# A change to a kernel

A Trainium2 kernel in raw Bass. Each change is traced through the code before it is run; then its result is given, and at the end why.

## The inputs

From the reference program:

~~~python
D_MODEL = 1024
BATCH = 1
SEQ = 256
DEPTH = 2
NSA_HEADS = 8
NSA_KV_GROUPS = 2
NSA_HPG = NSA_HEADS // NSA_KV_GROUPS
NSA_HEAD_DIM = 64
NSA_WIDTH = NSA_HEADS * NSA_HEAD_DIM
NSA_KV_WIDTH = NSA_KV_GROUPS * NSA_HEAD_DIM
NSA_N_KV = 6
CMP_BLOCK = 32
CMP_STRIDE = 16
SEL_BLOCK = 64
SEL_TOP_N = 16
WINDOW = 512
NSA_QBLOCK = 64
POOL_WINDOWS = (2, 4, 8, 16)
POOL_GROUPS = len(POOL_WINDOWS)
POOL_WIDTH = D_MODEL - NSA_WIDTH
POOL_GROUP_DIM = POOL_WIDTH // POOL_GROUPS
A_IN = NSA_WIDTH + NSA_N_KV * NSA_KV_WIDTH + 3 * NSA_HEADS + POOL_WIDTH
GLA_HEADS = 4
GLA_KEY_WIDTH = D_MODEL // 2
GLA_VAL_WIDTH = D_MODEL
GLA_DK = GLA_KEY_WIDTH // GLA_HEADS
GLA_DV = GLA_VAL_WIDTH // GLA_HEADS
GLA_GATE_RANK = 16
GLA_TAU = 16.0
GLA_CHUNK = 64
C_IN = 2 * GLA_KEY_WIDTH + 2 * GLA_VAL_WIDTH + GLA_GATE_RANK
D_FF = 4 * D_MODEL
N_EVEN = (DEPTH + 1) // 2
N_ODD = DEPTH // 2
ALPHA = (2 * DEPTH) ** 0.25
BETA = (8 * DEPTH) ** -0.25
LN_EPS = 1e-5
MASK_VALUE = -1e30
DEPTH_2 = 1
def setup_inputs(seed=0):
    out = dict(first_inputs(seed))
    for name, value in second_inputs(seed + 1).items():
        if name != "x":
            out[name + "_2"] = value
    return out
def setup_inputs(seed=0):
    import zlib
    import numpy as np
    out = dict(_drawn_inputs(seed))
    spreads = {}
    factors = {'a_cmp_pos': 8.0,
     'a_cmp_b1': 21.903,
     'c_gate_b': 5.487,
     'dn_norm_g_2': 2.846,
     'sgu_ln_g_2': 6.026,
     'sgu_ln_b_2': 37.303,
     'spatial_b_2': 2.9,
     'router_group_b_2': 6.204,
     'router_expert_b_2': 32.968,
     'ln2_b_2': 2.858}
    for name, (base, spread) in spreads.items():
        noise = np.random.default_rng([zlib.crc32(name.encode()), seed]).standard_normal(out[name].shape)
        drawn = base * np.exp(spread * noise) if base else spread * noise
        out[name] = __import__('jax').numpy.asarray(drawn.astype(out[name].dtype))
    for name, factor in factors.items():
        out[name] = (out[name] * factor).astype(out[name].dtype)
    return out
~~~

## The kernel

This version passes the check below. Parts that the changes do not touch are left out, as marked.

~~~python
from contextlib import ExitStack
import concourse.bass as bass
from concourse import mybir
ALU = mybir.AluOpType
ACT = mybir.ActivationFunctionType
AX = mybir.AxisListType
F32 = mybir.dt.float32
BF16 = mybir.dt.bfloat16
F32R = mybir.dt.float32r
P = 128
T = 256
TT = T // P
D = 1024
KT = D // P
BANK = 512
PIECE = 2048
# ... lines 17 to 28 left out
GROUPS = 4
PER_GROUP = NEXP // GROUPS
SLOT_TILES = GROUPS + 1
# ... lines 32 to 35 left out
def build(nc, A, out):
    def bc(ap, shape):
        return ap.broadcast_to(shape)
    with ExitStack() as ctx:
        def sb(name, shape, dt=F32):
            return ctx.enter_context(nc.sbuf_tensor(name, shape, dt))
        sems = {}
        def S(name):
            if name not in sems:
                sems[name] = ctx.enter_context(nc.semaphore(name))
            return sems[name]
        PS = ctx.enter_context(nc.psum_tensor("PS", [P, 8, BANK], F32))
# ... lines 48 to 72 left out
        NARROW_PARTS = (slice(0, 320), slice(320, 448))
# ... lines 74 to 80 left out
        slot_no = sb("slot_no", [P, SLOT_TILES * P])
# ... lines 82 to 87 left out
        first = sb("first", [P, 1], mybir.dt.int32)
# ... lines 89 to 136 left out
        a_S = carve(5664, 3, BANK)
        a_T = carve(7200, 3, BANK)
# ... lines 139 to 148 left out
        a_ps = carve(14240, 2, BANK)
        n_v = carve(13400, KT, T)
        f_h = carve(0, 4, BANK)
# ... lines 152 to 178 left out
        s_rn = carve(DB + 6156, 4 * BANK)
# ... lines 180 to 189 left out
        e_P = expert[:, 8192:9472].rearrange("p (t n) -> p t n", t=TT)
# ... lines 191 to 193 left out
        e_PT = expert[:, 12288:13568].rearrange("p (s n) -> p s n", s=SLOT_TILES)
        e_cl = expert[:, 13568:13584].rearrange("p (t a e) -> p t a e", t=TT, a=2)
# ... lines 196 to 199 left out
        e_c = carve(14816, SLOT_TILES, PER_GROUP)
        e_of = carve(14836, 4, GROUPS)
        r_hi, r_lo = (t[:].rearrange("p k n -> p (k n)").rearrange("p (t n) -> p t n", t=TT) for t in (o_hi, o_lo))
        e_hi, e_lo = (t[:, 0:TT] for t in (o_hi, o_lo))
# ... lines 204 to 206 left out
        def cols(pre, src, c0, n, first=0):
            for i in range(n):
                c = c0 + W * i
                chunks.append(((pre, first + i), [((0, P), src[:, c:c + W].rearrange("(k p) n -> p k n", p=P), (KT, W))]))
        def paired(pre, src, c0, n, first=0):
            for i in range(n):
                c, r = c0 + 2 * W * (i // 2), D // 2 * (i % 2)
                chunks.append(((pre, first + i), [((0, P), src[r:r + D // 2, c:c + 2 * W].rearrange("(k p) n -> p k n", p=P), (KT // 2, 2 * W))]))
        def rowsof(pre, src, r0, n, first=0):
            for i in range(n):
                r = r0 + W * i
                chunks.append(((pre, first + i), [((0, P), src[r:r + W, :].rearrange("(k p) n -> p k n", p=P), (2, D))]))
# ... lines 219 to 263 left out
        for e in range(NEXP):
            for h in range(2):
                ks = [(KT // 2 * h, KT // 2)] if (e, h) != (0, 0) else [(0, 2), (2, 2)]
                chunks.append((("gu", 2 * e + h), [(what, (e, k0), (kn, W)) for k0, kn in ks for what in ("gate", "up")]))
# ... lines 268 to 278 left out
        def parity(e, s):
            return s if s < TT else e % 2
# ... lines 281 to 284 left out
        def out_bank(t, half):
            return ((6, 7), (0, 2))[t][half]
# ... lines 287 to 289 left out
        first_expert = [name[0] for name, _ in chunks].index("gu")
# ... lines 291 to 294 left out
        before = []
# ... lines 296 to 301 left out
        for n, (name, parts) in enumerate(chunks):
            count[slots[n]] += 32 if name == ("gu", 0) else 16 * len(parts)
# ... lines 304 to 312 left out
        use, used = {}, [0] * 8
# ... lines 314 to 317 left out
        def claim(pe, name, bank):
            n = used[bank]
            used[bank] += 1
            use[name] = bank, n
            if n:
                pe.wait_ge(S(f"evac{bank}"), n)
            return PS[:, bank, :]
        def close(ins, name, chunk=None):
            bank, n = use[name]
            ins.then_inc(S(f"full{bank}"), 1)
            pieces_for[name] = reached[0]
            filled_by[name] = len(filled)
            if chunk is not None:
                release[chunk] = f"full{bank}", n + 1
        def full(eng, name):
            bank, n = use[name]
            eng.wait_ge(S(f"full{bank}"), n + 1)
            return PS[:, bank, :]
        def evacuated(ins, name):
            ins.then_inc(S(f"evac{use[name][0]}"), 1)
        def read_out(eng, name):
            bank, n = use[name]
# ... lines 340 to 346 left out
        def _(pe):
# ... lines 348 to 367 left out
            def high_products(out, w, x, token, first):
                for i in range(2):
                    a, b = (x[i], w) if token else (w, x[i])
                    mm(out, a, b, start=first and i == 0, stop=False, skip_group_check=True)
            def low_product(out, w, x, token, last):
                a, b = (x[0], w) if token else (w, x[0])
                return mm(out, a, b, start=False, stop=last, skip_group_check=True)
            def products(out, a_hi, a_lo, b_hi, b_lo, first, last):
                mm(out, a_hi, b_hi, start=first, stop=False, skip_group_check=True)
                mm(out, a_hi, b_lo, start=False, stop=False, skip_group_check=True)
                return mm(out, a_lo, b_hi, start=False, stop=last, skip_group_check=True)
            def by_feature(chunk, a_hi=x_hi, a_lo=x_lo, lo=0, hi=8, ready=None):
                n = take_high(chunk)
                wh, wl = colview(w_hi, n), colview(w_lo, n)
                ps = claim(pe, chunk, nxt(lo, hi))
                for m in range(2):
                    for k in range(KT):
                        if m == 0 and k % 2 == 0 and ready is not None:
                            read_out(pe, ready[k // 2])
                        c, o = slice(m * P, (m + 1) * P), slice(m * T, (m + 1) * T)
                        high_products(ps[:, o], wh[:, k, c], (a_hi[:, k, :], a_lo[:, k, :]), False, (m, k) == (0, 0))
                take_low(chunk)
                for m in range(2):
                    for k in range(KT):
                        c, o = slice(m * P, (m + 1) * P), slice(m * T, (m + 1) * T)
                        ins = low_product(ps[:, o], wl[:, k, c], (a_hi[:, k, :],), False, k == KT - 1)
                close(ins, chunk, chunk)
            def by_feature_twice(chunk, banks):
                n = take_high(chunk)
                wh, wl = colview(w_hi, n), colview(w_lo, n)
                turn[0] += 1
                names = [(chunk, m) for m in range(2)]
                for m in range(2):
                    ps = claim(pe, names[m], banks[m])
                    for k in range(KT):
                        mm(ps, wh[:, k, m * P:(m + 1) * P], x_both[:, :, k, :], start=k == 0, stop=False, skip_group_check=True)
                take_low(chunk)
                for m in range(2):
                    for k in range(KT):
                        ins = low_product(PS[:, banks[m], 0:T], wl[:, k, m * P:(m + 1) * P], (x_hi[:, k, :],), False, k == KT - 1)
                    close(ins, names[m], chunk if m else None)
            def very_first(chunk, lo, ready):
                n, reached[0] = part[chunk] % PARTS, part[chunk] + 1
                wh, wl = colview(w_hi, n), colview(w_lo, n)
                ps = claim(pe, chunk, nxt(lo, 8))
                for half in range(2):
                    ks = range(KT // 2 * half, KT // 2 * (half + 1))
                    pe.wait_ge(S("hi_split" if half else "first_hi"), 1)
                    for x_ in (x_hi, x_lo):
                        for m in range(2):
                            for k in ks:
# ... lines 419 to 423 left out
                                c, o = slice(m * P, (m + 1) * P), slice(m * T, (m + 1) * T)
                                mm(ps[:, o], wh[:, k, c], x_[:, k, :], start=x_ is x_hi and (m, k) == (0, 0), stop=False, skip_group_check=True)
                    pe.wait_ge(S("pieces_split" if half else "first_lo"), 1)
                    for m in range(2):
                        for k in ks:
                            c, o = slice(m * P, (m + 1) * P), slice(m * T, (m + 1) * T)
                            ins = low_product(ps[:, o], wl[:, k, c], (x_hi[:, k, :],), False, k == KT - 1)
                close(ins, chunk, chunk)
            def triples(chunk, bank, token=False):
                n = take_high(chunk)
                wh, wl = colview(w_hi, n), colview(w_lo, n)
                ps = claim(pe, chunk, bank)
                issued = 0
                for low in range(2):
                    if low:
                        take_low(chunk)
                    w_ = wl if low else wh
                    for m in range(2):
                        for k in range(KT):
                            c, o = slice(m * P, (m + 1) * P), slice(m * T, (m + 1) * T)
                            for i, x_ in enumerate((x_hi,) if low else (x_hi, x_lo)):
                                a, b = (x_[:, k, c], w_[:, k, :]) if token else (w_[:, k, c], x_[:, k, :])
                                ins = mm(ps[:, o], a, b, start=(low, m, k, i) == (0, 0, 0, 0), stop=bool(low) and k == KT - 1, skip_group_check=True)
# ... lines 447 to 452 left out
            def with_norm(chunk, bank, l):
                n = take(chunk)
                wh, wl = colview(w_hi, n), colview(w_lo, n)
                ps = claim(pe, chunk, bank)
                def high(m, b):
# ... lines 458 to 462 left out
                    for k in range(4 * b, 4 * b + 4):
                        if direct and k == 4 * b + 2:
                            pe.wait_ge(S("x_hi_vector"), 3 * l + 2 * m + b + (m == 0))
                        for i, w in enumerate((wh, wl)):
                            mm(ps[:, m * T:(m + 1) * T], x_hi[:, k, m * P:(m + 1) * P], w[:, k, :],
                               start=(m, k, i) == (0, 0, 0), stop=False, skip_group_check=True)
                def low(m, b):
                    pe.wait_ge(S("x_split"), 4 * (l + 1) + 2 * m + b + 1)
                    for k in range(4 * b, 4 * b + 4):
                        ins = mm(ps[:, m * T:(m + 1) * T], x_lo[:, k, m * P:(m + 1) * P], wh[:, k, :],
                                 start=False, stop=k == KT - 1, skip_group_check=True)
# ... lines 474 to 484 left out
            def pair_with_norm(pre, i, l):
# ... lines 486 to 488 left out
                def part(t, b, x_, w, first=False, last=False):
                    for k in range(KT // 2):
                        if x_ is x_hi and k == 2 and (t, b) != (0, 1):
                            pe.wait_ge(S("x_hi_vector"), 3 * l + 2 * t + b + (t == 0))
                        ins = mm(ps[t], x_[:, KT // 2 * b + k, t * P:(t + 1) * P], w[:, k, :], start=first and k == 0,
                                 stop=last and k == KT // 2 - 1, skip_group_check=True)
# ... lines 495 to 503 left out
                wh, wl = (w[:, n, :].rearrange("p (k n) -> p k n", k=KT // 2) for w in (w_hi, w_lo))
                rounded(0, 0)
                part(0, 0, x_hi, wh, first=True)
                part(0, 0, x_hi, wl)
                low(0, 0, wh)
# ... lines 509 to 515 left out
                part(1, 0, x_hi, wh, first=True)
                part(1, 0, x_hi, wl)
                spent(low(1, 0, wh), names[0])
# ... lines 519 to 522 left out
                for t in range(TT):
                    close(part(t, 1, x_hi, wl_, last=True), names[t], names[1] if t else None)
                    filled.append(names[t])
            def pair(pre, i, banks):
                names, ps, issued = ((pre, i), (pre, i + 1)), [None, None], 0
                for half in range(2):
                    n = take_high(names[half])
                    wh, wl = (w[:, n, :].rearrange("p (k n) -> p k n", k=KT // 2) for w in (w_hi, w_lo))
                    for j in range(2):
                        if half == 0:
                            ps[j] = claim(pe, names[j], banks[j])
                        for low in range(2):
                            if low and j == 0:
                                take_low(names[half])
                            for m in range(2):
                                c, o = slice((2 * j + m) * P, (2 * j + m + 1) * P), slice(m * T, (m + 1) * T)
                                for k in range(KT // 2):
                                    last = k == KT // 2 - 1
                                    for h, x_ in enumerate((x_hi,) if low else (x_hi, x_lo)):
                                        ins = mm(ps[j][:, o], (wl if low else wh)[:, k, c], x_[:, KT // 2 * half + k, :],
                                                 start=(half, low, m, k, h) == (0, 0, 0, 0, 0), stop=(half, low) == (1, 1) and last, skip_group_check=True)
                                        issued += 1
                                        if (low, m) == (1, 1) and last:
# ... lines 546 to 552 left out
            def token_pair(pre, i, banks, a_hi=x_hi, a_lo=x_lo, ready=None):
                names, ps, issued = ((pre, i), (pre, i + 1)), [None, None], 0
                for half in range(2):
                    n = take_high(names[half])
                    wh, wl = (w[:, n, :].rearrange("p (k n) -> p k n", k=KT // 2) for w in (w_hi, w_lo))
                    for j in range(2):
                        if half == 0:
                            ps[j] = claim(pe, names[j], banks[j])
                        c = slice(j * P, (j + 1) * P)
                        for low in range(2):
                            if low and j == 0:
                                take_low(names[half])
                            for k in range(KT // 2):
                                if (low, j) == (0, 0) and k % 2 == 0 and ready is not None:
                                    read_out(pe, ready[(KT // 2 * half + k) // 2])
                                last = low == 1 and k == KT // 2 - 1
                                for h, a_ in enumerate((a_hi,) if low else (a_hi, a_lo)):
                                    ins = mm(ps[j], a_[:, KT // 2 * half + k, c], (wl if low else wh)[:, k, :],
                                             start=(half, low, k, h) == (0, 0, 0, 0), stop=half == 1 and last, skip_group_check=True)
                                    issued += 1
                                    if last:
# ... lines 574 to 587 left out
            def by_token(chunk, lo=0, hi=8):
                n = take_high(chunk)
                wh, wl = colview(w_hi, n), colview(w_lo, n)
                ps = claim(pe, chunk, nxt(lo, hi))
                for t in range(TT):
                    for k in range(KT):
                        c = slice(t * P, (t + 1) * P)
                        high_products(ps[:, t * W:(t + 1) * W], wh[:, k, :], (x_hi[:, k, c], x_lo[:, k, c]), True, (t, k) == (0, 0))
                take_low(chunk)
                for t in range(TT):
                    for k in range(KT):
                        c = slice(t * P, (t + 1) * P)
                        ins = low_product(ps[:, t * W:(t + 1) * W], wl[:, k, :], (x_hi[:, k, c],), True, k == KT - 1)
                close(ins, chunk, chunk)
            def row_products(n, k0, t, half, first, last):
                wh, wl = rowview(w_hi, n), rowview(w_lo, n)
                for k in range(2):
                    c, b = slice(t * P, (t + 1) * P), slice(half * BANK, (half + 1) * BANK)
                    ins = products(PS[:, 2 * t + half, :], o_hi[:, k0 + k, c], o_lo[:, k0 + k, c], wh[:, k, b], wl[:, k, b],
                                   first and k == 0, last and k == 1)
                return ins
            def by_rows(chunk, k0, pre, first):
                n = take_high(chunk)
                wh, wl = rowview(w_hi, n), rowview(w_lo, n)
                for low in range(2):
                    if low:
                        take_low(chunk)
                    for t in range(TT):
                        for half in range(2):
                            if first and not low:
                                claim(pe, (pre, t, half), 2 * t + half)
                            for k in range(2):
                                c, b, out = slice(t * P, (t + 1) * P), slice(half * BANK, (half + 1) * BANK), PS[:, 2 * t + half, :]
                                if low:
                                    ins = low_product(out, wl[:, k, b], (o_hi[:, k0 + k, c],), True, False)
                                else:
                                    high_products(out, wh[:, k, b], (o_hi[:, k0 + k, c], o_lo[:, k0 + k, c]), True, first and k == 0)
# ... lines 625 to 655 left out
            def with_x(ps, name):
                pe.wait_ge(S("narrow_split"), 1 if name == "wga" else 2)
                o, n = NARROW[name]
                for k in range(KT):
                    c = slice(o + k * n, o + k * n + ps.shape[0])
                    ins = products(ps, n_hi[:, c], n_lo[:, c], x_hi[:, k, :], x_lo[:, k, :], k == 0, k == KT - 1)
# ... lines 662 to 724 left out
                            spent(ins, ("sout", i))
                    close(ins, ("m4", 1, half), ("sout", 3) if half else None)
            def gathered(out, r, k, slots, first):
                for t in range(TT):
                    ins = mm(out, r[:, t, k * P:(k + 1) * P], e_P[:, t, slots], start=first and t == 0, stop=t == TT - 1, skip_group_check=True)
                return ins
            def gate_up(e, half):
                if (e, half) == (0, 0):
                    n = part[("gu", 0)] % PARTS
                    pe.wait_ge(S("first_high"), 1)
                else:
                    n = take_high(("gu", 2 * e + half))
                wh, wl = (w[:, n, :].rearrange("p (u k n) -> p k u n", u=2, k=KT // 2) for w in (w_hi, w_lo))
                tiles = tiles_of(e)
                todo = [(low, s) for low in range(2) for s in tiles] if e == 0 else [(low, s) for s in tiles for low in range(2)]
                for low, s in todo:
                    if low:
                        ps = PS[:, use[("gu", e, s)][0], :]
# ... lines 743 to 749 stand in the diff
                        x = tuple(t[:, KT // 2 * half + k, :] for t in (xh, xl))
                        if (e, s, low) == (0, 0, 0) and k % 2 == 0:
                            for what in ("x0h", "x0l"):
                                read_out(pe, (what, KT // 4 * half + k // 2))
                            if (half, k) == (0, 2):
                                take_high(("gu", 0))
                        if low:
                            ins = low_product(ps, wl[:, k], x, True, half == 1 and k == KT // 2 - 1)
                        else:
                            high_products(ps, wh[:, k], x, True, (half, k) == (0, 0))
                    if low and half:
                        close(ins, ("gu", e, s), ("gu", 2 * e + 1) if s == tiles[-1] else None)
                    elif low and s == tiles[-1]:
                        spent(ins, ("gu", 2 * e))
                    yield
            def rest_gathered(k):
                for i, (what, r) in enumerate((("xsh", r_hi), ("xsl", r_lo))):
# ... lines 767 to 773 stand in the diff
                        ins = nc.tensor.transpose(ps[:, o:o + P], e_P[:, t, i * P:(i + 1) * P].bitcast(F32), ident[:])
                close(ins, ("PT", j))
            def hidden_spread(e, s):
                read_out(pe, ("gu", e, s))
                ps = claim(pe, ("hT", e, s), 2 + parity(e, s))
# ... lines 779 to 796 stand in the diff
            def expert_down(e):
                n = take_high(("ed", e))
                wh, wl = rowview(w_hi, n), rowview(w_lo, n)
                i, j = e // PER_GROUP, e % PER_GROUP
                for s in tiles_of(e):
                    read_out(pe, ("hT", e, s))
                    c = slice(parity(e, s) * P, parity(e, s) * P + P)
                    def part_of(low, half):
                        b, out = slice(half * BANK, (half + 1) * BANK), PS[:, y_bank(s, half), :]
                        for k in range(2):
                            h_hi, h_lo = e_hi[:, k, c], e_lo[:, k, c]
                            if low:
                                ins = low_product(out, wl[:, k, b], (h_hi,), True, e in last_of and k == 1)
                            else:
                                high_products(out, wh[:, k, b], (h_hi, h_lo), True, j == 0 and k == 0)
                        if low and e in last_of:
                            close(ins, ("y", s, half), ("ed", e) if half and s else None)
                        elif (low, half) == (1, 1) and s:
# ... lines 815 to 824 left out
            def spread(t, tiles, first=False, last=False, halves=(0, 1)):
                for half in halves:
                    if first:
                        claim(pe, ("m5", t, half), out_bank(t, half))
                    out = PS[:, out_bank(t, half), :]
                    for s in tiles:
                        read_out(pe, ("y", s, half))
                        for i, y in enumerate(e_y[s]):
                            ins = mm(out, e_PT[:, s, t * P:(t + 1) * P], y[:, half * BANK:(half + 1) * BANK],
                                     start=first and (s, i) == (tiles[0], 0), stop=last and (s, i) == (tiles[-1], 1), skip_group_check=True)
                    if last:
                        close(ins, ("m5", t, half), ("ed", NEXP - 1) if (t, half) == (1, 1) else None)
# ... lines 837 to 841 left out
            for t in range(TT):
                pe.wait_ge(S(f"x_in{t}"), 16)
                for j in range(4):
                    for k in (2 * j, 2 * j + 1):
                        o = (k - 2 * j) * T + t * P
                        ins = nc.tensor.transpose(PS[:, j, o:o + P], xt[:, t, k * P:(k + 1) * P], ident[:])
# ... lines 848 to 868 left out
            cmp_used.extend(use["ac1"])
# ... lines 870 to 875 left out
            for g in range(2):
                mm(ps[g * 64:g * 64 + 64, 0:15], w2c[:, 0, :], a_g1[:, g * 15:g * 15 + 15], start=True, stop=True, skip_group_check=True)
            for g in range(2):
                ins = mm(ps[:, P + g * 64:P + g * 64 + 64], a_g1v[:, g].rearrange("p i c -> p (i c)"), w2c[:, 1, :], start=True, stop=True, skip_group_check=True)
# ... lines 880 to 898 left out
            def scores(u):
# ... lines 900 to 903 left out
                mm(ps.rearrange("p (h k) -> p h k", h=nh)[:, :, t * P:nk], identb[:], maskb[:].unsqueeze(1).broadcast_to([P, nh, P]),
                   start=True, stop=False, skip_group_check=True)
                for i in range(nh):
                    head = (h * nh + i)
                    ins = mm(ps[:, i * nk:(i + 1) * nk], a_q[:, head, t * P:(t + 1) * P], a_kk[:, g, a, 0:nk],
                             start=False, stop=True, skip_group_check=True)
# ... lines 910 to 920 left out
            def values(u, n):
# ... lines 922 to 924 left out
                for kb in range(1 + t):
                    o = h * nh * P
                    ins = mm(PS[:, t, o:o + nh * P], a_v2[kb][:, a, 64 * g:64 * g + P],
                             a_T[:, n % 3, kb * nh * P:(kb + 1) * nh * P], start=False, stop=(kb == t), skip_group_check=True)
# ... lines 929 to 941 left out
            for t in range(TT):
                claim(pe, ("o", t), t)
                for g in range(2):
                    for i in range(4):
                        mm(PS[:, t, i * P:(i + 1) * P], a_vc2[:, i, 64 * g:64 * g + P], a_pcT[:, g, t, :],
                           start=(g + i == 0), stop=False, skip_group_check=True)
# ... lines 948 to 1025 left out
            for j in range(2):
                ps = claim(pe, ("gu", j), nxt())
                for h in (2 * j, 2 * j + 1):
                    ins = mm(ps[:, (h - 2 * j) * T:(h - 2 * j + 1) * T], c_k2[:, h, :], c_v[:, 0, h * T:(h + 1) * T], start=True, stop=True)
                close(ins, ("gu", j))
# ... lines 1031 to 1033 left out
            for j in range(2):
                read_out(pe, ("gu", j))
            for h in range(4):
                ps = claim(pe, ("go", h), nxt())
                for e in range(2):
                    for t in range(TT):
                        ins = mm(ps[:, e * T + t * P:e * T + (t + 1) * P], c_v[:, t, h * T + e * P:h * T + (e + 1) * P], c_at[:, t, h, :],
                                 start=(t == 0), stop=(t == 0), skip_group_check=True)
                    ins = mm(ps[:, e * T + P:(e + 1) * T], c_S[:, h, e * P:(e + 1) * P], c_q3[:, h, :], start=False, stop=True, skip_group_check=True)
# ... lines 1043 to 1269 left out
            def kept_busy(n):
                for _ in range(n):
                    mm(PS[:, 5, :].rearrange("p (a b) -> p a b", a=4), identb[:], maskb[:].unsqueeze(1).broadcast_to([P, 4, P]), start=True, stop=True)
# ... lines 1273 to 1281 left out
            mm(ps[:, 0:12].rearrange("p (a g) -> p a g", a=3)[:, 0:2], onesb[:], start_of[:].unsqueeze(1).broadcast_to([P, TT, GROUPS]),
               start=True, stop=False, skip_group_check=True)
            pe.wait_ge(S("routed"), 1)
            mm(ps[:, 0:4], trib[:], in_group[:, 0], start=False, stop=True, skip_group_check=True)
            for o in (4, 8):
                mm(ps[:, o:o + 4], onesb[:], in_group[:, 0], start=False, stop=False, skip_group_check=True)
            pe.wait_ge(S("routed"), 2)
            for o, last in ((4, trib), (8, onesb)):
                ins = mm(ps[:, o:o + 4], last[:], in_group[:, 1], start=False, stop=True, skip_group_check=True)
            close(ins, "rank")
            kept_busy(9)
            pe.wait_ge(S("placed"), 1)
            pe.wait_ge(S("r_hi"), TT)
            for what, r, banks in (("x0h", r_hi, (6, 7, 2, 3)), ("x0l", r_lo, (4, 5, 6, 7))):
                if r is r_lo:
                    pe.wait_ge(S("r_split"), TT)
                for j in range(4):
                    ps = claim(pe, (what, j), banks[j])
                    for k in (2 * j, 2 * j + 1):
                        ins = gathered(ps[:, (k - 2 * j) * T:(k - 2 * j + 1) * T], r, k, slice(0, T), k == 2 * j)
# ... lines 1302 to 1317 stand in the diff
            placement_turned(0)
            placement_turned(1)
            expert_down(0)
            placement_turned(2)
            for e in range(2, NEXP):
                if e == PER_GROUP:
                    for what in ("xsh", "xsl"):
                        read_out(pe, (what, KT - 1))
                advance(gate_up(e, 0))
                hidden_turned(e - 1)
                advance(gate_up(e, 1))
                expert_down(e - 1)
                if e == NEXP - 3:
# ... lines 1331 to 1341 stand in the diff
            steps = [0]
            def after(ins):
                steps[0] += 1
                ins.then_inc(S("vec_step"), 1)
                ve.wait_ge(S("vec_step"), steps[0])
            pieces = [0]
            def split_ahead(n, ahead=PARTS - 1):
                while pieces[0] < min(n + ahead, len(split)):
                    m = pieces[0]
                    pieces[0] += 1
                    ve.wait_ge(S("hi_split"), m + 1)
                    v.tensor_tensor(w_lo[:, m % PARTS], ring_at(index[split[m]]), w_hi[:, m % PARTS].bitcast(F32), ALU.subtract)\
                        .then_inc(S("pieces_split"), 1)
            def bank(name, ahead=PARTS - 1):
                split_ahead(pieces_for[name], ahead)
                return full(ve, name)
            def read(name, ahead=PARTS - 1):
                split_ahead(pieces_for[name], ahead)
                read_out(ve, name)
# ... lines 1361 to 1366 left out
            def moments(l, t, alpha, halves=(0, 1), ahead=1):
                if l:
                    ve.wait_ge(S("xt_ready"), TT * (l - 1) + t + 1)
                for n in halves:
                    ps = bank((f"m{l}", t, n), ahead)
                    r, x = res[:, t, n * BANK:(n + 1) * BANK], xt[:, t, n * BANK:(n + 1) * BANK]
                    evacuated(v.scalar_tensor_tensor(r, x, alpha, ps, ALU.mult, ALU.add), (f"m{l}", t, n))
                    read((f"m{l}", t, n), ahead)
                    ins = v.bn_stats(st[:, 16 * t + 6 * n:16 * t + 6 * n + 6], r)
                after(ins)
                if n == 0:
                    return
                v.bn_aggr(st[:, 16 * t + 12:16 * t + 14], st[:, 16 * t:16 * t + 12]).then_inc(S("variance"), 1)
            def normalize(t):
                ve.wait_ge(S("deviation"), n_norm[0] * TT + t + 1)
                after(v.reciprocal(st[:, 16 * t + 15:16 * t + 16], st[:, 16 * t + 14:16 * t + 15]))
                for n in range(2):
                    r = res[:, t, n * BANK:(n + 1) * BANK]
                    v.tensor_scalar(r, r, st[:, 16 * t + 12:16 * t + 13], st[:, 16 * t + 15:16 * t + 16], ALU.subtract, ALU.mult).then_inc(S("normed"), 1)
            def low_half(l, t, b):
# ... lines 1387 to 1391 left out
                ks, ts = slice(4 * b, 4 * b + 4), slice(t * P, (t + 1) * P)
                v.tensor_tensor(x_lo[:, ks, ts], n_v[:, ks, ts], x_hi[:, ks, ts].bitcast(F32), ALU.subtract).then_inc(S("x_split"), 1)
            def affine_half(l, t, b):
                ps = bank((f"nT{l}", t, b, 1), 0 if t else 1)
                ks, ts = slice(4 * b + 2, 4 * b + 4), slice(t * P, (t + 1) * P)
# ... lines 1397 to 1399 left out
                evacuated(ins, (f"nT{l}", t, b, 1))
                if (t, b) != (0, 1):
                    read_out(ve, (f"nT{l}", t, b, 1))
                    v.tensor_copy(x_hi[:, ks, ts], n_v[:, ks, ts]).then_inc(S("x_hi_vector"), 1)
            def last_norm(l, alpha):
                ve.wait_ge(S("affine"), 32 * 7)
                def half(ap, t, n):
                    return ap[:, t, n * BANK:(n + 1) * BANK]
                def centred(t):
                    ve.wait_ge(S("variance"), n_norm[0] * TT + t + 1)
                    for n in range(2):
                        r = half(res, t, n)
                        v.scalar_tensor_tensor(r, r, st[:, 16 * t + 12:16 * t + 13], half(gb, 0, n), ALU.subtract, ALU.mult).then_inc(S("centred"), 1)
                def scaled(t):
                    ve.wait_ge(S("deviation"), n_norm[0] * TT + t + 1)
                    after(v.reciprocal(st[:, 16 * t + 15:16 * t + 16], st[:, 16 * t + 14:16 * t + 15]))
                    for n in range(2):
                        ve.wait_ge(S("centred"), 2 * t + n + 1)
                        v.scalar_tensor_tensor(half(xt, t, n), half(res, t, n), st[:, 16 * t + 15:16 * t + 16], half(gb, 1, n), ALU.mult, ALU.add)\
# ... lines 1419 to 1427 stand in the diff
                moments(l, 0, alpha)
                normalize(0)
                moments(l, 1, alpha, (0,))
                affine_half(l, 0, 0)
                affine_half(l, 0, 1)
                moments(l, 1, alpha, (1,))
                low_half(l, 0, 0)
                normalize(1)
                n_norm[0] += 1
                low_half(l, 0, 1)
                affine_half(l, 1, 0)
                affine_half(l, 1, 1)
                low_half(l, 1, 0)
                low_half(l, 1, 1)
            n_norm = [0]
            v.memset(rows, 0.0).then_inc(S("rows_zero"), 1)
            v.memset(ones[:], 1.0)
            v.memset(cst[:, 0:1], LN_EPS)
            v.memset(cst[:, 1:2], NORM_EPS)
# ... lines 1447 to 1460 left out
            halves = [slice(h * PIECE // 2, (h + 1) * PIECE // 2) for h in range(2)]
            ve.wait_ge(S("first_weights"), 16)
            v.tensor_copy(w_hi[:, 0, halves[0]], ring[:, 0, halves[0]]).then_inc(S("first_hi"), 1)
            for h in range(2):
# ... lines 1465 to 1469 left out
                v.tensor_tensor(w_lo[:, 0, halves[h]], ring[:, 0, halves[h]], w_hi[:, 0, halves[h]].bitcast(F32), ALU.subtract)\
# ... lines 1471 to 1558 left out
            for t in range(TT):
                ve.wait_ge(S("attn_hi"), t + 1)
                ps = bank(("o", t)).rearrange("p (i q) -> p i q", i=4)
                c = slice(t * P, (t + 1) * P)
# ... lines 1563 to 1610 left out
            for t in range(TT):
                read(("gb", t))
                ts = slice(t * P, (t + 1) * P)
# ... lines 1614 to 1634 left out
            for j in range(2):
                ps = bank(("gu", j))
                evacuated(v.tensor_copy(flat(c_S[:, 2 * j:2 * j + 2]), ps), ("gu", j))
# ... lines 1638 to 1672 left out
            def gated(hb):
# ... lines 1674 to 1679 left out
                for j in range(2):
# ... lines 1681 to 1683 left out
                    v.tensor_tensor(o, o, s_rn[:, j * BANK:(j + 1) * BANK], ALU.mult).then_inc(S("dn_gated"), 1)
# ... lines 1685 to 1696 left out
            for hb in range(2):
                hs = slice(4 * hb, 4 * hb + 4)
# ... lines 1699 to 1705 left out
                def convolve(n):
# ... lines 1707 to 1711 left out
                    first = (n // 2) * 8 + 4 * hb + 2 * (n % 2)
                    for tap in range(3, -1, -1):
                        for m in range(2):
                            o, x = s_acc[:, n % 2, m], s_raw[:, n % 2, m, tap:tap + T]
                            wt = cw[:, tap * 24 + first + m:tap * 24 + first + m + 1]
# ... lines 1717 to 1729 left out
                for n in range(4):
                    ve.wait_ge(S("qk_rnorm"), 4 * hb + n + 1)
                    x = flat((s_q if n < 2 else s_k)[:, 2 * (n % 2):2 * (n % 2) + 2])
                    v.scalar_tensor_tensor(x, x, float(P) ** -0.5 if n < 2 else 1.0, s_rn[:, n * BANK:(n + 1) * BANK],
# ... lines 1734 to 1786 left out
            for t in range(TT):
                ve.wait_ge(S("v_gelu"), 4)
                for i in range(2):
                    ins = v.bn_stats(st[:, 16 * t + 6 * i:16 * t + 6 * i + 6], u_v[:, t, i * BANK:(i + 1) * BANK])
# ... lines 1791 to 1823 left out
            for i in range(4):
# ... lines 1825 to 1830 left out
                if i % 2:
                    for j in (i - 1, i):
                        ps = bank(("yT", j)).rearrange("p (k t) -> p k t", k=4)
                        ve.wait_ge(S("y_hi"), j + 1)
                        ks, ts = slice(4 * (j // 2), 4 * (j // 2) + 4), slice(j % 2 * P, (j % 2 + 1) * P)
# ... lines 1836 to 1842 left out
            def centred(t):
                ve.wait_ge(S("variance"), n_norm[0] * TT + t + 1)
                for n in range(2):
                    b = slice(n * BANK, (n + 1) * BANK)
                    v.scalar_tensor_tensor(xt[:, t, b], res[:, t, b], st[:, 16 * t + 12:16 * t + 13], gb[:, 0, b], ALU.subtract, ALU.mult)\
                        .then_inc(S("r_centred"), 1)
            def scaled(t):
                ve.wait_ge(S("deviation"), n_norm[0] * TT + t + 1)
                after(v.reciprocal(st[:, 16 * t + 15:16 * t + 16], st[:, 16 * t + 14:16 * t + 15]))
                for n in range(2):
                    ve.wait_ge(S("r_centred"), 2 * t + n + 1)
                    x = xt[:, t, n * BANK:(n + 1) * BANK]
                    ins = v.scalar_tensor_tensor(x, x, st[:, 16 * t + 15:16 * t + 16], gb[:, 1, n * BANK:(n + 1) * BANK], ALU.mult, ALU.add)
# ... lines 1856 to 1869 left out
            moments(4, 0, ALPHA2, ahead=0)
            centred(0)
            scaled(0)
            moments(4, 1, ALPHA2, (0,), 0)
            group_of(0)
            moments(4, 1, ALPHA2, (1,), 0)
# ... lines 1876 to 1899 left out
            v.tensor_reduce(first[:], largest, AX.X, ALU.max).then_inc(S("first_known"), 1)
# ... lines 1901 to 1906 left out
            def placed(slots):
                for t in range(TT):
                    ins = v.tensor_scalar(e_P[:, t, slots], slot_no[:, slots], sm(4)[:, t, 0:1], None, ALU.is_equal)
                ins.then_inc(S("placed"), 1)
            placed(slice(0, T))
            low_rows(0)
            low_rows(1)
            placed(slice(T, SLOT_TILES * P))
            for j in range(4):
                evacuated(v.tensor_copy(flat(x_lo[:, 2 * j:2 * j + 2]), full(ve, ("x0l", j))), ("x0l", j))
            split_ahead(part[("gu", 0)] + 1, 0)
# ... lines 1918 to 1923 left out
            split_ahead(part[("gu", 1)] + 1, 0)
# ... lines 1925 to 1931 left out
            after(v.tensor_copy(e_cl[:, :, 0], sm(8)))
            v.tensor_tensor(e_cl[:, :, 1], sm(8), e_cl[:, :, 0].bitcast(F32), ALU.subtract).then_inc(S("combined"), 1)
            split_ahead(part[("gu", 2)] + 1, 0)
            ps = full(ve, "ct")[:, 0:8 * SLOT_TILES].rearrange("p (s a e) -> p s a e", s=SLOT_TILES, a=2)
            after(v.tensor_copy(e_c, ps[:, :, 0]))
            evacuated(v.tensor_tensor(e_c, e_c, ps[:, :, 1], ALU.add), "ct")
            read_out(ve, "ct")
            def hidden(e):
                for s in tiles_of(e):
                    ps = bank(("gu", e, s))
                    ve.wait_ge(S("expert_silu"), h_count(e, s))
                    evacuated(v.scalar_tensor_tensor(e_h[:, parity(e, s)], ps[:, W:], e_c[:, s, e % PER_GROUP:e % PER_GROUP + 1],
                                                     e_sg[:, parity(e, s)], ALU.mult, ALU.mult), ("gu", e, s))
            def hidden_low(e):
                for s in tiles_of(e):
                    ps = bank(("hT", e, s))[:, 0:T].rearrange("p (k n) -> p k n", k=2)
                    ve.wait_ge(S("expert_hi"), h_count(e, s))
                    c = slice(parity(e, s) * P, parity(e, s) * P + P)
                    evacuated(v.tensor_tensor(e_lo[:, :, c], ps, e_hi[:, :, c].bitcast(F32), ALU.subtract), ("hT", e, s))
            def rows_low(e):
                for s in tiles_of(e):
                    for half in range(2):
                        b = slice(half * BANK, (half + 1) * BANK)
# ... lines 1955 to 1960 left out
            def spread_low(e):
                ps = bank(("hT", e, SLOT_TILES - 1)).rearrange("p (k n) -> p k n", k=2)
                ve.wait_ge(S("expert_hi"), h_count(e, SLOT_TILES - 1))
                evacuated(v.tensor_tensor(e_lo, ps, e_hi.bitcast(F32), ALU.subtract), ("hT", e, SLOT_TILES - 1))
# ... lines 1965 to 1978 left out
        def _(act):
# ... lines 1980 to 2020 left out
            def layer_norm(l, last=False):
# ... lines 2022 to 2024 left out
                if not last:
# ... lines 2026 to 2033 left out
                if not last:
# ... lines 2035 to 2043 left out
            half = slice(PIECE // 2, PIECE)
# ... lines 2045 to 2108 left out
            for j in range(2):
                ps = bank(("ap", j))
                for g in (2 * j, 2 * j + 1):
                    o = slice((g - 2 * j) * T, (g - 2 * j + 1) * T)
# ... lines 2113 to 2129 left out
            for t in range(TT):
                copy(("gv", t), c_v[:, t, 0:BANK])
# ... lines 2132 to 2147 left out
            for t in range(TT):
                copy(("gv", 2 + t), c_v[:, t, BANK:])
# ... lines 2150 to 2174 left out
            def keep_filled(name):
                while kept[0] < filled_by[name]:
# ... lines 2177 to 2179 left out
                    if what == "uv" and i >= 6:
                        copy(chunk, u_v[:, i % 2, BANK:])
# ... lines 2182 to 2198 left out
            def rnorm(what, hb, N, scale, out):
                def r(m):
                    return s_rn[:, m * BANK:(m + 1) * BANK]
# ... lines 2202 to 2217 left out
            for t in range(TT):
                copy(("uv", 4 + t), u_v[:, t, 0:BANK])
# ... lines 2220 to 2303 left out
            for i in range(4):
                read(("uv", 4 + i))
                g = u_v[:, i % 2, i // 2 * BANK:(i // 2 + 1) * BANK]
                a(g, g, ACT.Gelu).then_inc(S("v_gelu"), 1)
            def u_half(i):
                copy(("uv", i), u_u[:, i % 2, i // 2 * BANK:(i // 2 + 1) * BANK], func=ACT.Gelu)
# ... lines 2310 to 2363 left out
            m = part[("gu", 0)]
            sem, value = landed[("gu", 0)]
            w_first, r_first = (w.rearrange("p (u k n) -> p u k n", u=2, n=W) for w in (w_hi[:, m % PARTS], ring_at(index[("gu", 0)])))
# ... lines 2367 to 2372 left out
            split_ahead(part[("gu", 1)] + 1, 0)
# ... lines 2374 to 2376 left out
            split_ahead(part[("gu", 2)] + 1, 0)
            def gate(e):
                for s in tiles_of(e):
                    ps = bank(("gu", e, s))
                    a(e_sg[:, parity(e, s)], ps[:, 0:W], ACT.Silu).then_inc(S("expert_silu"), 1)
            def hidden_high(e):
                for s in tiles_of(e):
                    ps = bank(("hT", e, s))[:, 0:T].rearrange("p (k n) -> p k n", k=2)
                    c = slice(parity(e, s) * P, parity(e, s) * P + P)
                    a(e_hi[:, :, c], ps, ACT.Copy).then_inc(S("expert_hi"), 1)
            def rows_high(e):
                for s in tiles_of(e):
                    for half in range(2):
                        ps = bank(("y", s, half))
                        a(e_y[s][0][:, half * BANK:(half + 1) * BANK], ps, ACT.Copy).then_inc(S("expert_rows"), 1)
# ... lines 2392 to 2394 left out
            def placement_out(j):
                ps = bank(("PT", j))
                n = min(2, SLOT_TILES - 2 * j)
                evacuated(a(flat(e_PT[:, 2 * j:2 * j + n]), ps[:, 0:n * T], ACT.Copy), ("PT", j))
# ... lines 2399 to 2410 left out
            ps = bank(("hT", NEXP - 1, SLOT_TILES - 1)).rearrange("p (k n) -> p k n", k=2)
            a(e_hi, ps, ACT.Copy).then_inc(S("expert_hi"), 1)
            rows_high(NEXP - 2)
            layer_norm(5, last=True)
        @block.gpsimd
        def _(pool):
# ... lines 2417 to 2450 left out
            gp.iota(slot_no[:].bitcast(mybir.dt.int32), pattern=[[1, SLOT_TILES * P]], base=1, channel_multiplier=0)
# ... lines 2452 to 2526 left out
            read_out(pool, ("gu", 1, 1))
            load_affine(6)
        @block.sync
        def _(sp):
# ... lines 2531 to 2580 left out
            for n, (name, parts) in enumerate(chunks):
# ... lines 2582 to 2595 left out
                if name[0] in ("gu", "ed"):
                    if first_group is None:
                        sp.wait_ge(S("first_known"), 1)
                        first_group = sp.value_load(first[0:1, 0:1], min_val=0, max_val=GROUPS - 1)
# ... lines 2600 to 2611 left out
            for i in range(2 * TT):
                t, c = i // 2, slice(i % 2 * BANK, (i % 2 + 1) * BANK)
# ... lines 2614 to 2635 left out
~~~

## The check

Each version is built for the chip and then run in the instruction-level simulator with its race detector on. The run must end, and the outputs must be finite and agree with the reference within bounds. A version can fail by a data race, a semaphore race, a deadlock, NaN or inf, wrong values, a read of memory that it has not written, or a refusal by the build. The simulator fills memory that was never written with NaN and refuses most reads of bytes that still belong to an earlier tile.

## Change 1, to the kernel above

~~~diff
--- before.py
+++ after.py
@@ -743,7 +743,7 @@
                         if s == tiles[0]:
                             take_low(("gu", 2 * e + half))
                     else:
-                        ps = PS[:, use[("gu", e, s)][0], :] if half else claim(pe, ("gu", e, s), parity(e, s))
+                        ps = PS[:, use[("gu", e, s)][0], :] if half else claim(pe, ("gu", e, s), parity(e, s) + 2 * (e == 1))
                     ps = ps.rearrange("p (u n) -> p u n", u=2)
                     xh, xl = slot_x(x_hi, xs_hi, s), slot_x(x_lo, xs_lo, s)
                     for k in range(KT // 2):
@@ -767,7 +767,7 @@
                     ps = claim(pe, (what, k), 4 + 2 * (k % 2) + i)
                     close(gathered(ps[:, 0:3 * P], r, k, slice(T, SLOT_TILES * P), True), (what, k))
             def placement_turned(j):
-                ps = claim(pe, ("PT", j), 2 + (j + 1) % 2)
+                ps = claim(pe, ("PT", j), j % 2)
                 for i in range(2 * j, min(2 * j + 2, SLOT_TILES)):
                     for t in range(TT):
                         o = (i - 2 * j) * T + t * P
@@ -779,18 +779,17 @@
                 for k in range(2):
                     ins = mm(ps[:, k * T:(k + 1) * T], e_h[:, parity(e, s), k * P:(k + 1) * P], e_PT[:, s].bitcast(F32), start=True, stop=True)
                 close(ins, ("hT", e, s))
-            def last_down(t):
+            def last_down(t, half):
                 n = take(("ed", NEXP - 1))
                 wh, wl = rowview(w_hi, n), rowview(w_lo, n)
                 read_out(pe, ("hT", NEXP - 1, SLOT_TILES - 1))
-                for half in range(2):
-                    for k in range(2):
-                        b, c = slice(half * BANK, (half + 1) * BANK), slice(t * P, (t + 1) * P)
-                        products(PS[:, out_bank(t, half), :], e_hi[:, k, c], e_lo[:, k, c], wh[:, k, b], wl[:, k, b], False, False)
+                for k in range(2):
+                    b, c = slice(half * BANK, (half + 1) * BANK), slice(t * P, (t + 1) * P)
+                    products(PS[:, out_bank(t, half), :], e_hi[:, k, c], e_lo[:, k, c], wh[:, k, b], wl[:, k, b], False, False)
             def hidden_turned(e):
                 for s in tiles_of(e):
                     read_out(pe, ("gu", e, s))
-                    ps = claim(pe, ("hT", e, s), 2 + parity(e, s))
+                    ps = claim(pe, ("hT", e, s), parity(e, s) + 2 * (e > 0))
                     for k in range(2):
                         ins = nc.tensor.transpose(ps[:, k * P:(k + 1) * P], e_h[:, parity(e, s), k * P:(k + 1) * P], ident[:])
                     close(ins, ("hT", e, s))
@@ -1302,16 +1301,19 @@
                     close(ins, (what, j))
             for half in range(2):
                 advance(gate_up(0, half))
-            pe.wait_ge(S("combined"), 1)
-            ps = claim(pe, "ct", 2)
-            for s in range(SLOT_TILES):
-                for t in range(TT):
-                    ins = mm(ps[:, 8 * s:8 * s + 8], e_P[:, t, s * P:(s + 1) * P],
-                             e_cl[:, t].rearrange("p a e -> p (a e)"), start=(s, t) == (0, 0), stop=t == TT - 1, skip_group_check=True)
-            close(ins, "ct")
+            def combination_by_slot():
+                pe.wait_ge(S("combined"), 1)
+                ps = claim(pe, "ct", 6)
+                for s in range(SLOT_TILES):
+                    for t in range(TT):
+                        ins = mm(ps[:, 8 * s:8 * s + 8], e_P[:, t, s * P:(s + 1) * P],
+                                 e_cl[:, t].rearrange("p a e -> p (a e)"), start=(s, t) == (0, 0), stop=t == TT - 1, skip_group_check=True)
+                close(ins, "ct")
             pe.wait_ge(S("placed"), 2)
             for half in range(2):
                 for i, _ in enumerate(gate_up(1, half)):
+                    if (half, i) == (0, 1):
+                        combination_by_slot()
                     rest_gathered(KT // 2 * half + i)
                 if half == 0:
                     hidden_turned(0)
@@ -1331,11 +1333,12 @@
                     spread(0, range(SLOT_TILES - 1), first=True)
             hidden_spread(NEXP - 1, SLOT_TILES - 1)
             spread(1, range(SLOT_TILES - 1), first=True, halves=(0,))
-            last_down(0)
-            spread(0, (SLOT_TILES - 1,), last=True)
-            spread(1, range(SLOT_TILES - 1), first=True, halves=(1,))
-            last_down(1)
-            spread(1, (SLOT_TILES - 1,), last=True)
+            for t in range(TT):
+                for half in range(2):
+                    last_down(t, half)
+                    spread(t, (SLOT_TILES - 1,), last=True, halves=(half,))
+                if t == 0:
+                    spread(1, range(SLOT_TILES - 1), first=True, halves=(1,))
         @block.vector
         def _(ve):
             v = nc.vector
@@ -1419,9 +1422,8 @@
                             .then_inc(S("xt_ready"), 1)
                 moments(l, 0, alpha)
                 centred(0)
-                moments(l, 1, alpha, (0,))
                 scaled(0)
-                moments(l, 1, alpha, (1,))
+                moments(l, 1, alpha)
                 centred(1)
                 scaled(1)
             def layer_norm(l, alpha):
~~~

### Trace

1. The hunks in order.
- gate_up: for e == 1 the claim goes to bank parity + 2.
- placement_turned: PT0, PT1, PT2 go from banks 3, 2, 3 to banks 0, 1, 0.
- last_down: takes a half, so it is called four times instead of two.
- hidden_turned: hT(0, s) moves to bank parity; later experts stay at 2 + parity.
- "ct" moves from bank 2, before `pe.wait_ge(S("placed"), 2)`, to bank 6, inside gate_up(1, 0) at i == 1.
- Tail: last_down and the closing spread alternate per half.
- last_norm on Vector: both halves of moments(l, 1) now follow scaled(0).

2. Tiles of experts 0 and 1. The body of tiles_of is left out. `rest_gathered(KT // 2 * half + i)` covers k = 0..7 over two halves only if gate_up(1, half) yields four times, so there are two tiles and two `low` values. x0h and x0l gather slots 0..255, so the tiles are 0 and 1 and parity gives 0 and 1. For e = 1 the order is (s0 high), (s0 low), (s1 high), (s1 low).

3. Does gu(1) in banks 2 and 3 collide with an earlier user? x0h used banks `(6, 7, 2, 3)`, so j = 2 and j = 3 are the printed predecessors. claim waits `evac{bank}` for the running count n, and use is filled in PE trace order, so the counts follow the move. gate_up(0) has already done read_out on all x0h. Both banks are free and the two accumulations stay open there. hidden_turned(0) now writes banks 0 and 1, so its starts do not clear bits in 2 or 3. The PSUM page scopes such a clear to one bank.

4. Does the lost wait expose e_sg? Formerly gu(1, s) claimed gu(0, s)'s bank and so waited for hidden(0). Now it does not, and gate(1) writes e_sg[parity], the slot hidden(0) reads. gate(1) waits for full of ("gu", 1, s), raised by `if low and half: close(...)`, that is in half 1. Between the halves PE runs hidden_turned(0), whose `read_out(pe, ("gu", e, s))` waits for hidden(0) on both tiles. The chain is hidden(0), evac0/1, PE, full2/3, gate(1): ordered.

5. The same for e_h: hidden(1) overwrites what the transposes of hidden_turned(0) read. Those transposes precede the closing matmul of gu(1, s) on PE, and the TensorE page says matmuls start and complete in program order. The full increment sits on that closing matmul, so hidden(1) is behind the transposes.

6. "ct" in bank 6. The last user is x0l j = 2, from banks `(4, 5, 6, 7)`, evacuated by Vector's tensor_copy; claim waits for it. Then rest_gathered(1) claims 4 + 2*1 = 6 for xsh and 7 for xsl, so it waits for ct's evacuation. Does Vector reach that without PE's later work? Its order is `combined`, `split_ahead(part[("gu", 2)] + 1, 0)`, `full(ve, "ct")`, evacuate. In the old PE order ct came before any xs product, so nothing Vector does up to combined can need one. The split needs hi_split, and ACT's `split_ahead(part[("gu", 2)] + 1, 0)` stands before gate is even defined. PE itself needs gu2's low piece at (s0 low), just before ct, and Vector makes that before it waits for ct. No cycle.

7. Could Vector or ACT want an xs product before ct is out? Vector's ct lines come first, and hidden(0) reads e_c, so it follows. In the old code gu(1, 0) waited for hidden(0) before rest_gathered(0), so gate(0) and hidden(0) already precede every xs evacuation. ct now comes after xs 0 on PE, but claiming it needs only x0l. No hold-up there.

8. ct's contents. Its matmuls read all of e_P and e_cl; PE has waited for placed 2 and combined 1. start is set at (0, 0) only, which clears bank 6; later s find clear bits and overwrite, then t = 1 adds. Vector finds the bank through use["ct"], set during the PE trace.

9. PT banks. PT0 on bank 0 waits for hT(0, 0)'s evacuation, PT1 on bank 1 for hT(0, 1)'s, PT2 on bank 0 for PT0's. hidden_low(0) and placement_out(0) need none of the later PE work. Then gate_up(2, 0) claims bank 0 and waits for PT2's copy by ACT. Could ACT put gate(2) or hidden_high(1) before placement_out(2)? Its sequence is left out, but the old code bounds it: hT(1, 1) claimed bank 3 behind PT2 and preceded the closing of gu(2). hidden_high(1) covers both tiles, so placement_out(2) must precede both calls. Its split-ahead reaches at most PARTS - 1 pieces beyond those taken by PT2, which asks only for earlier chunks. The suspected cycle does not form.

10. hT(1, s) in banks 2 and 3 now follows gu(1, s) in the same bank: read_out of gu(1, s) comes first, then the claim. hidden(1) waits only for gu(1) and gate(1), already filled. Pool's `read_out(pool, ("gu", 1, 1))` resolves to evac3 at the new count, the same event as before. From e = 2 on, the alternation is unchanged.

11. Tail. The sequence is last_down(0, 0), spread and close (0, 0), last_down(0, 1), spread and close (0, 1), then spread(1, first, half 1) claiming bank 2, then (1, 0) in bank 0 and (1, 1) in bank 2. Bank 0 was claimed by the earlier `halves=(0,)` call. Each bank gets one start, the last_down products with start False, and a stop at tile 4, i = 1. The release of ed stays on (1, 1), the last user of wh and wl. take's body is left out; the old code already took this chunk twice. Step 11 leaves the sums unchanged up to addition order.

12. last_norm. scaled(0) needs deviation for t = 0, which follows variance from moments(l, 0), already issued; it also preceded part of moments(l, 1) before. Now the first `xt_ready` wait for t = 1 comes after scaled(0), which raises xt_ready twice. Can those increments stand in for layer 4's second one? With l = 5 the value is 2*4 + 2 = 10. The writer of xt[:, 1] is scaled(1) of the router norm, which runs on Vector, far earlier; its increment line is left out. PE's `pe.wait_ge(S("r_hi"), TT)` needs both rounded rows, and the m5 products that moments(5, 0) waits for come after them. So xt[:, 1] was final before scaled(0), which writes only xt[:, 0].

13. moments(l, 1) with both halves ends in one `after` on the second bn_stats; the first precedes it in Vector's strict FIFO, and then bn_aggr reads columns of t = 1 only. variance still counts once per t.

14. Weighing: no fault found on the printed lines. The riskiest new access is gate(1) writing e_sg once gu(1) no longer shares gu(0)'s bank; `read_out(pe, ("gu", e, s))` in hidden_turned(0), ahead of the half-1 close, closes it. What remains is the unseen ACT order, which the old bank waits bound. The forecast is a pass.

Verdict before the run: it passes the check (chance of passing: 88 in 100).

### Result

The version passed the check. It also gave the right result on a Trainium2 chip.

## Why change 1 passed

A near version deadlocked:

~~~text
DeadlockException: Deadlock detected!
simulate(): machine quiescent with 45 timeline(s) still parked — deadlock:
  core 0 I-10993: parked on SemWait { wait: SyncWait { sync_type: semaphore, id: 119, ant_name: Some("full4"), wait_mode: sem_ge_imm, wait_value: Some(68), wait_reg: None }, receive_overhead_ns: 8 }
  core 0 I-11518: parked on SemWait { wait: SyncWait { sync_type: semaphore, id: 110, ant_name: Some("evac1"), wait_mode: sem_ge_imm, wait_value: Some(37), wait_reg: None }, receive_overhead_ns: 8 }
[cut]
~~~

From that version to this one:

~~~diff
--- before.py
+++ after.py
@@ -744,5 +744,5 @@
                             take_low(("gu", 2 * e + half))
                     else:
-                        ps = PS[:, use[("gu", e, s)][0], :] if half else claim(pe, ("gu", e, s), parity(e, s))
+                        ps = PS[:, use[("gu", e, s)][0], :] if half else claim(pe, ("gu", e, s), parity(e, s) + 2 * (e == 1))
                     ps = ps.rearrange("p (u n) -> p u n", u=2)
                     xh, xl = slot_x(x_hi, xs_hi, s), slot_x(x_lo, xs_lo, s)
@@ -768,5 +768,5 @@
                     close(gathered(ps[:, 0:3 * P], r, k, slice(T, SLOT_TILES * P), True), (what, k))
             def placement_turned(j):
-                ps = claim(pe, ("PT", j), 2 + (j + 1) % 2)
+                ps = claim(pe, ("PT", j), j % 2)
                 for i in range(2 * j, min(2 * j + 2, SLOT_TILES)):
                     for t in range(TT):
@@ -790,5 +790,5 @@
                 for s in tiles_of(e):
                     read_out(pe, ("gu", e, s))
-                    ps = claim(pe, ("hT", e, s), 2 + parity(e, s))
+                    ps = claim(pe, ("hT", e, s), parity(e, s) + 2 * (e > 0))
                     for k in range(2):
                         ins = nc.tensor.transpose(ps[:, k * P:(k + 1) * P], e_h[:, parity(e, s), k * P:(k + 1) * P], ident[:])
@@ -1304,5 +1304,5 @@
             def combination_by_slot():
                 pe.wait_ge(S("combined"), 1)
-                ps = claim(pe, "ct", 2)
+                ps = claim(pe, "ct", 6)
                 for s in range(SLOT_TILES):
                     for t in range(TT):
~~~

Moving "ct" behind the first two yields of `gate_up(1, 0)` is where a cycle could most easily form. Vector runs `hidden(0)` only after `full(ve, "ct")`, and `hidden(0)` evacuates `gu(0, s)` from banks 0 and 1. PE must therefore reach ct without needing those banks. `parity(e, s) + 2 * (e == 1)` ensures this: `gu(1, 0)` claims bank 2, last used by x0h.

In the near version, `gu(1, 0)` claimed bank 0. By the code, PE then waits for `hidden(0)`, Vector waits for ct, and PE's ct stands behind the blocked claim. That PE wait is not among the two printed lines. The `evac1` line is likely Pool's `read_out(pool, ("gu", 1, 1))`, since that tile was in bank 1 there. The `full4` line is likely an engine waiting for `("xsh", 0)`, which PE issues after the same claim.

The other bank changes follow. With `gu(1, 0)` open in bank 2, a ct there would wait for `hidden(1)`, so ct uses bank 6, freed by x0l. `hT(0, s)` moves to banks 0 and 1, and PT follows it. The deciding rule is in the code: `claim` waits for every earlier evacuation of its bank.

The trace in hindsight. The forecast was right. Steps 3 and 6 decided it: step 3 shows that banks 2 and 3 come from x0h, and step 6 that PE reaches ct without anything Vector makes after ct. Step 4 names the lost wait for `hidden(0)` but follows it only as a hazard on `e_sg`; that this wait would close a cycle with the moved ct is left unsaid.

Step 2 infers `tiles_of` from the yield count, and step 9 bounds ACT's left-out order through the old bank waits. The pass settles that doubt for the simulated schedule, and the correct chip result agrees with it.

To carry over. When a producer is moved later on an engine's queue, list every bank claim that now stands before it and check that no claim waits for an evacuation which itself needs that producer.
